# A change to a kernel

A Trainium2 kernel in raw Bass. Each change is traced through the code before it is run; then its result is given, and at the end why.

## The inputs

From the reference program:

~~~python
D_MODEL = 1024
BATCH = 1
SEQ = 1024
DEPTH = 1
DEC_BATCH = 8
DEC_SEQ = 8
PAST_LEN = 4096
PAGE_SIZE = 128
MIX_W = D_MODEL
POOL_W = MIX_W // 2
POOL_WINDOWS = (2, 4, 8, 16)
N_POOL_GROUPS = len(POOL_WINDOWS)
POOL_GROUP_W = POOL_W // N_POOL_GROUPS
POOL_HIST = max(POOL_WINDOWS) - 1
N_HEADS = 8
V_DIM = (MIX_W - POOL_W) // N_HEADS
NOPE_DIM = 64
ROPE_DIM = 32
Q_LORA = D_MODEL // 4
KV_LORA = D_MODEL // 4
IN_W = POOL_W + Q_LORA + KV_LORA + ROPE_DIM
D_FF = 4 * D_MODEL
N_MOD = 6
ROPE_BASE = 10000.0
EPS = 1e-6
Q_BLOCK = 128
SOFTMAX_SCALE = 1.0 / math.sqrt(NOPE_DIM + ROPE_DIM)
NEG_INF = -1e30
kernel_name = "hymba_pool_mla_adaln_decode_step"
_drawn_inputs = setup_inputs
def setup_inputs(seed: int = 0) -> dict:
    key = jax.random.key(seed)
    ks = jax.random.split(key, 32)
    f32 = jnp.float32
    n_pages = PAST_LEN // PAGE_SIZE
    n_used = DEC_BATCH * n_pages
    n_phys = n_used + n_used // 4
    nrm = lambda k, shape, s: jax.random.normal(k, shape, f32) * s
    page_table = jax.random.permutation(ks[0], n_phys)[:n_used].reshape(DEC_BATCH, n_pages).astype(jnp.int32)
    return {
        "x_prompt": nrm(ks[1], (BATCH, SEQ, D_MODEL), 1.0),
        "x_sample": nrm(ks[2], (DEC_BATCH, DEC_SEQ, D_MODEL), 1.0),
        "cache_latent": nrm(ks[3], (DEPTH, n_phys, PAGE_SIZE, KV_LORA), 1.0),
        "cache_krope": nrm(ks[4], (DEPTH, n_phys, PAGE_SIZE, ROPE_DIM), 1.0),
        "state_pool": nrm(ks[5], (DEPTH, DEC_BATCH, POOL_HIST, POOL_W), 1.0),
        "page_table": page_table,
        "c_prompt": nrm(ks[6], (BATCH, D_MODEL), 1.0),
        "c_sample": nrm(ks[7], (DEC_BATCH, D_MODEL), 1.0),
        "w_mod": nrm(ks[8], (DEPTH, D_MODEL, N_MOD * D_MODEL), 0.5 * D_MODEL ** -0.5),
        "b_mod": nrm(ks[9], (DEPTH, N_MOD * D_MODEL), 0.02),
        "g_mix": 1.0 + nrm(ks[10], (DEPTH, D_MODEL), 0.05),
        "w_in": nrm(ks[11], (DEPTH, D_MODEL, IN_W), D_MODEL ** -0.5),
        "g_q": 1.0 + nrm(ks[12], (DEPTH, Q_LORA), 0.05),
        "w_uq": nrm(ks[13], (DEPTH, Q_LORA, N_HEADS, NOPE_DIM + ROPE_DIM), Q_LORA ** -0.5),
        "g_kv": 1.0 + nrm(ks[14], (DEPTH, KV_LORA), 0.05),
        "w_uk": nrm(ks[15], (DEPTH, KV_LORA, N_HEADS, NOPE_DIM), KV_LORA ** -0.5),
        "w_uv": nrm(ks[16], (DEPTH, KV_LORA, N_HEADS, V_DIM), KV_LORA ** -0.5),
        "w_pool": nrm(ks[17], (DEPTH, N_POOL_GROUPS, POOL_GROUP_W, POOL_GROUP_W), POOL_GROUP_W ** -0.5),
        "pool_scale": 1.0 + nrm(ks[18], (DEPTH, POOL_W), 0.1),
        "w_out": nrm(ks[19], (DEPTH, MIX_W, D_MODEL), MIX_W ** -0.5),
        "g_mlp": 1.0 + nrm(ks[20], (DEPTH, D_MODEL), 0.05),
        "w_up": nrm(ks[21], (DEPTH, D_MODEL, D_FF), D_MODEL ** -0.5),
        "w_down": nrm(ks[22], (DEPTH, D_FF, D_MODEL), D_FF ** -0.5),
        "g_final": 1.0 + nrm(ks[23], (D_MODEL,), 0.05),
    }
def setup_inputs(seed=0):
    import zlib
    import numpy as np
    out = dict(_drawn_inputs(seed))
    spreads = {}
    factors = {'cache_latent': 8.0,
     'cache_krope': 8.0,
     'g_q': 8.0,
     'w_uk': 2.96,
     'pool_scale': 3.03,
     'g_mlp': 2.741}
    for name, (base, spread) in spreads.items():
        noise = np.random.default_rng([zlib.crc32(name.encode()), seed]).standard_normal(out[name].shape)
        drawn = base * np.exp(spread * noise) if base else spread * noise
        out[name] = __import__('jax').numpy.asarray(drawn.astype(out[name].dtype))
    for name, factor in factors.items():
        out[name] = (out[name] * factor).astype(out[name].dtype)
    return out
~~~

## The kernel

This version passes the check below. Parts that the changes do not touch are left out, as marked.

~~~python
from contextlib import ExitStack
import concourse.bass as bass
from concourse import mybir
F32 = mybir.dt.float32
F32R = mybir.dt.float32r
I32 = mybir.dt.int32
U32 = mybir.dt.uint32
ALU = mybir.AluOpType
ACT = mybir.ActivationFunctionType
AX_X = mybir.AxisListType.X
RMAX = bass.bass_isa.ReduceOp.max
P = 128
D = 1024
KD = D // P
TP = 1024
PT = TP // P
NB, NS = 8, 8
# ... lines 18 to 21 left out
DN, DR, DV = 64, 32, 64
DQ = DN + DR
C = 256
CC = C // P
# ... lines 26 to 29 left out
PADL = 16
FF = 4096
FG = 4
PAGES = 32
# ... lines 34 to 43 left out
UNITS = [("rope", 0)] + [("latents", n) for n in range(9)] + [("rope", 1)] + [("latents", n) for n in range(9, 16)]
# ... lines 45 to 49 left out
class Chain:
    def __init__(self, eng, sem, settle=None):
        self.eng, self.sem, self.n, self.loop, self.settle = eng, sem, 0, None, settle
    def __call__(self, ins):
        ins.then_inc(self.sem, 1)
        self.n += 1
        self.eng.wait_ge(self.sem, self.n if self.loop is None else self.loop[0] * self.loop[1] + self.n)
# ... lines 57 to 64 left out
def build(nc, x_p, x_s, cache_lat, cache_kr, state, table, c_p, c_s, w_mod, b_mod, g_mix, w_in, g_q, w_uq,
# ... lines 66 to 70 left out
    def sem(name):
        if name not in sems:
            sems[name] = ctx.enter_context(nc.semaphore(name))
        return sems[name]
# ... lines 75 to 110 left out
    idx = sm("idx", [P, NB, 5], U32)
# ... lines 112 to 196 left out
    s_sb = (at("s_sb0", [P, PAGES + 1, 64], F32, X0),
            at("s_sb1", [P, PAGES + 1, 64], F32, R0 + 90112))
    q_cur = at("q_cur", [P, CC, 2 * 64], F32R, X0 + 24832)
    qr_cur = at("qr_cur", [P, 4, 2 * 64], F32R, X0 + 25856)
    latn = at("latn", [P, CC, TS], F32, X0 + 27904)
    latn_c = at("latn_c", [P, CC, NS], F32, X0 + 28416)
    krn_c = at("krn_c", [DR, NS], F32, X0 + 28480)
    idx_c = at("idx_c", [P, 2, 5], U32, X0 + 28512)
# ... lines 205 to 207 left out
    srd = at("srd", [64, 1], F32, X0 + 29344)
    o_b = at("o_b", [64, C], F32, X0 + 29376)
    s_lo = at("s_lo", [P, 2, 256], F32, X0 + 30400)
    lat_new = at("lat_new", [NS, 2, C], F32, X0 + 32448)
    sn_lo = at("sn_lo", [NS, 64], F32, X0 + 34496)
    wuv_all = at("wuv_all", [P, CC, H * DV], F32, R0)
    page = at("page", [P, 2, PAGES, C], F32, R0)
    pkr = at("pkr", [P, 2, PAGES, DR], F32, R0 + 65536)
# ... lines 216 to 238 left out
    psa = ctx.enter_context(nc.psum_tensor("psa", [P, 8 * 512], F32))
    def bank(i):
        return psa[:, 512 * i:512 * i + 512]
# ... lines 242 to 244 left out
    def norm_act(act, x_ready, between):
# ... lines 246 to 266 left out
        act.activation(hhi[:, :, TP:T], sqb[:, 0, :, PL:PL + TS], ACT.Copy).then_inc(sem("n_hi"), 1)
# ... lines 268 to 279 left out
    def norm_dve(v, chain, ready):
        for b, (c0, N) in blocks():
# ... lines 282 to 285 left out
            v.tensor_tensor(s[:, 0, :N], s[:, 0, :N], s[:, 1, :N], ALU.add).then_inc(sem("n_sum"), 1)
# ... lines 287 to 290 left out
        for b, (c0, N) in blocks():
            n = PL if b == 2 else N
            for c in range(KD):
                v.scalar_tensor_tensor(out=sqb[:, b % 2, c, :n], in0=xT[:, c, c0:c0 + n], scalar=A1[:, c, 0:1],
                                       in1=rrb[:, b, :n], op0=ALU.mult, op1=ALU.mult).then_inc(sem("n_t"), 1)
# ... lines 296 to 310 left out
    def add_square(v, n, slot, k, acc, sqc):
        v.wait_ge(sem("n_sq"), 3 + 8 * (k - 1) + n + 1)
        v.tensor_tensor(acc[:, :], acc[:, :], sqc[:, slot, :], ALU.add).then_inc(sem("n_add"), 1)
    def mod_matmuls(pe, w, out, chunks=range(KD)):
# ... lines 315 to 324 left out
    def _(sp):
# ... lines 326 to 332 left out
        for q in range(4):
            with nc.allow_non_contiguous_dma(reason="page numbers"):
                sp.dma_start(ptab[q:q + 4 * PAGES - 3:4, :], table.rearrange("b g -> g b")).then_inc(sem("table_in"), 16)
# ... lines 336 to 372 left out
        sp.dma_start(pool_s[:, 0:HIST - NS, :], state[:, NS:HIST, :]).then_inc(sem("stored"), 16)
        sp.wait_ge(sem("latents"), TT)
# ... lines 375 to 380 left out
        for b in range(NB):
            sp.dma_start(pool_s[b, HIST - NS:HIST, :], hist_s[b * NS:b * NS + NS, :]).then_inc(sem("stored"), 16)
# ... lines 383 to 406 left out
        with sp.Fori(0, NB // 2) as i:
            for u in range(2):
                sp.wait_ge(sem("pv5"), 4 * (2 * i + u) + 4)
                sp.dma_start(lat_new[:, u, :], lat_s[bass.ds((2 * i + u) * NS, NS), :]).then_inc(sem(f"new_in{u}"), 16)
# ... lines 411 to 413 left out
        with sp.Fori(0, KD // 2) as i:
            for u in range(2):
                sp.wait_ge(sem("wo_split"), 2 * i + u + 1)
                sp.dma_start(wraw[:, u, :].rearrange("p (k n) -> p k n", k=KD),
                             w_out3[:, :, bass.ds((2 * i + u) * P, P)]).then_inc(sem(f"wo_in{u}"), 16)
        w_up3 = w_up.rearrange("(k p) n -> p k n", p=P)
        with sp.Fori(0, FF // (FG * P)) as i:
            for j, (kind, f) in enumerate(MLP_JOBS):
                sp.wait_ge(sem("w_split"), 8 * i + j + 1)
                if kind == "up":
                    sp.dma_start(wraw[:, j % 2, :].rearrange("p (k n) -> p k n", k=KD),
                                 w_up3[:, :, bass.ds((FG * i + f) * P, P)]).then_inc(sem(f"w_in{j % 2}"), 16)
                else:
                    sp.dma_start(wraw[:, j % 2, :], w_down[bass.ds((FG * i + f) * P, P), :]).then_inc(sem(f"w_in{j % 2}"), 16)
# ... lines 428 to 435 left out
    def _(g):
        def settle():
            g.sem_inc(sem("settled"), 1)
        chain = Chain(g, sem("pool_chain"), settle)
        def split(hi, lo, src):
            chain(g.tensor_scalar(hi, src, 1.0, 0.0, ALU.mult, ALU.add))
# ... lines 442 to 472 left out
        g.sem_inc(sem("wuk_split"), 1)
        g.sem_inc(sem("cat_done"), 2)
        def store_heads(i, u, w, after):
# ... lines 476 to 478 left out
            settle()
            rows, cols = slice(u * DV, u * DV + DV), slice(w * 512, w * 512 + 512)
            hi, lo = hhi[rows, bass.ds(4 + i, 1), cols], hlo[rows, bass.ds(4 + i, 1), cols]
# ... lines 482 to 484 left out
            settle()
        def split_wuk(hh):
            g.wait_ge(sem("wuk_in"), 16 * (hh + 1))
            g.wait_ge(sem("k_mm"), 2 * hh + 1)
            settle()
            split(wuk_hi[:, :, :], wuk_lo[:, :, :], wuk_raw[:, :, :]).then_inc(sem("wuk_split"), 1)
        def split_v(hh, slot, q):
            if q == 0:
                g.wait_ge(sem("pv_mm"), 2 * hh + 2)
                settle()
            src = v_all[:, 2 * q:2 * q + 2, bass.ds(hh * DV, DV)]
# ... lines 496 to 501 left out
        def heads(i, last):
            for u in range(2):
                hh = 2 * i + u
                more = not (last and u)
                for t in range(PT):
                    n = (t + 1) * P
                    g.wait_ge(sem("rden"), 8 * hh + t + 1)
                    settle()
                    g.tensor_scalar(prob[:, t % 2, :n], prob[:, t % 2, :n], rden[:, t % 2:t % 2 + 1], 1.0,
                                    ALU.mult, ALU.mult).then_inc(sem("p_ready"), 1)
# ... lines 512 to 517 left out
                if more:
                    split_v(hh + 1, 1 - u, 3)
                    g.wait_ge(sem("v_split"), 4 * hh + 8)
                store_heads(i, u, 1, 8)
        with g.Fori(0, H // 2 - 1) as i:
            chain.enter(i, 2 * (1 + 4 + 2))
            heads(i, False)
            chain.leave(H // 2 - 1)
        heads(H // 2 - 1, True)
        barrier(g, 3)
# ... lines 528 to 558 stand in the diff
        with g.Fori(0, KD // 2) as i:
            chain.enter(i, 2)
            for u in range(2):
                g.wait_ge(sem(f"wo_in{u}"), 16 * i + 16)
                g.wait_ge(sem("wo_mm"), 2 * i + u + 1)
# ... lines 564 to 571 stand in the diff
                g.wait_ge(sem(f"w_in{j % 2}"), 64 * i + 16 * (j // 2 + 1))
                if kind == "up":
                    g.wait_ge(sem("up_mm"), 4 * i + f + 1)
                    hi, lo = wr_hi[:, f % 2, :], wr_lo[:, f % 2, :]
                else:
                    if f == 0:
                        g.wait_ge(sem("down_mm"), 8 * i + 1)
                    hi, lo = wd_hi[:, f, :], wd_lo[:, f, :]
                settle()
                split(hi, lo, wraw[:, j % 2, :]).then_inc(sem("w_split"), 1)
            chain.leave(FF // (FG * P))
    @block.tensor
    def _(pe):
# ... lines 585 to 629 left out
        for t in range(TT):
            n = tile_rows(t)
            if t >= 2:
                pe.wait_ge(sem("latents"), t - 1)
            if t % 3 == 0:
                pe.wait_ge(sem("h_ready"), t // 3 + 1)
            for c in range(KD):
                if t == 0 and c % 2 == 0:
                    pe.wait_ge(sem("split"), c // 2 + 1)
                for q, (x, w) in enumerate(products(hhi, hlo, wv_hi, wv_lo)):
                    for half, (w0, w1) in enumerate(((0, C), (C, WT))):
# ... lines 641 to 644 left out
        for m in range(NG):
            pe.wait_ge(sem("split"), 5 + m)
            if m == 1:
                pe.wait_ge(sem("hist_ev"), 1)
                pe.wait_ge(sem("latents"), TT)
# ... lines 650 to 653 left out
            for c in range(KD):
                for q, (w, x) in enumerate(products(wh, wl, hhi, hlo)):
# ... lines 656 to 660 left out
        for t in range(TT):
            n = tile_rows(t)
            pe.wait_ge(sem("latents"), t + 1)
# ... lines 664 to 671 left out
            pe.transpose(bank(5 + t % 2)[0:DR, 0:n], krot[:n, t, :], ident[:n, :n]).then_inc(sem("turned"), 1)
# ... lines 673 to 722 left out
        pe.sem_inc(sem("q_turned"), 1)
        pe.sem_inc(sem("k_mm"), 1)
        pe.sem_inc(sem("pv_mm"), 4)
# ... lines 726 to 741 left out
        def scores(hh, t):
# ... lines 743 to 745 left out
            for k0 in range(0, n, 512):
                k1 = min(n, k0 + 512)
                for q, (a, x) in enumerate(products(qT_hi, qT_lo, kT_hi, kT_lo)):
# ... lines 749 to 764 left out
        def values(hh, u, w):
# ... lines 766 to 769 left out
            for j in range(4 * w + 4):
                c0 = max(0, j - 4 * w) * P
                for q, x in enumerate((ptb_hi, ptb_lo)):
# ... lines 773 to 775 left out
        def heads(i, last):
            for u in range(2):
# ... lines 778 to 800 left out
                pe.sem_inc(sem("settled"), 1)
# ... lines 802 to 810 left out
        for h in range(H):
            for c in range(CC):
                mm = pe.transpose(bank(h // 2)[0:DN, (h % 2) * C + c * P:(h % 2) * C + c * P + P],
# ... lines 814 to 828 left out
        pe.sem_inc(sem("pv5"), 8)
        pe.sem_inc(sem("s_done"), 1)
        pe.sem_inc(sem("s5_mm"), 3)
        def turn_unit(b, u, turns, unit):
            kind, n = UNITS[unit]
            if kind == "latents" and n % 4 == 0:
                pe.wait_ge(sem(f"page_in{u}{n // 4}"), turns)
            pe.wait_ge(sem("t_lo"), 18 * b + unit + 1)
            for k in range(4):
                if kind == "rope":
                    r = 16 * n + 4 * k
                    src = pkr[:, u, r:r + 4, :].rearrange("p r c -> p (r c)")
                else:
                    src = page[:, u, 2 * n + k // 2, (k % 2) * P:(k % 2) * P + P]
                mm = pe.transpose(bank(unit % 3)[:, k * P:k * P + P], src, ident[:, :])
            mm.then_inc(sem("t_mm"), 1)
        def key_scores(b, n):
            pe.wait_ge(sem("t_lo"), 18 * b + max(UNITS.index(("latents", n)), UNITS.index(("rope", n // 8))) + 4)
            if n % 2 == 0:
                pe.wait_ge(sem("s_add"), 8 * b + n // 2 + 1)
            for r in range(2):
                tile = 2 * n + r
                out = bank(3 + n // 2 % 2)[:, (n % 2 * 2 + r) * P:(n % 2 * 2 + r) * P + P]
                kr = slice((tile // 4 % 4) * P, (tile // 4 % 4) * P + P)
                for c in range(CC):
                    cols = slice((2 * r + c) * P, (2 * r + c) * P + P)
                    pe.matmul(out, lr_hi[:, n % 3, cols], q_cur[:, c, :], start=(c == 0), stop=False)
                    pe.matmul(out[:, 0:64], lr_lo[:, n % 3, cols], q_cur[:, c, 0:64], start=False, stop=False)
                pe.matmul(out, kr_hi[:, kr], qr_cur[:, tile % 4, :], start=False, stop=False)
                mm = pe.matmul(out[:, 0:64], kr_lo[:, kr], qr_cur[:, tile % 4, 0:64], start=False, stop=True)
# ... lines 859 to 882 stand in the diff
            pe.sem_inc(sem("settled"), 1)
# ... lines 884 to 916 stand in the diff
            rows = slice((h % 2) * DV, (h % 2) * DV + DV)
            for c in range(CC):
                mm = pe.matmul(bank(6)[rows, h // 2 * TS:h // 2 * TS + TS], wuv_all[:, c, h * DV:h * DV + DV],
                               oT[:, c, h, :, :].rearrange("p b s -> p (b s)"), start=(c == 0), stop=(c == CC - 1))
        mm.then_inc(sem("at_mm"), 1)
        pe.wait_ge(sem("at_lo"), 1)
        def gemm(wh, wl, x_hi, x_lo, banks, chunks):
            for c in range(chunks):
                for q, (w, x) in enumerate(products(wh(c), wl(c), x_hi, x_lo)):
                    for b, (c0, N) in blocks():
                        mm = pe.matmul(bank(banks + b)[:, :N], w, x[:, c, c0:c0 + N],
                                       start=(c == 0 and q == 0), stop=(c == chunks - 1 and q == 2))
            return mm
        pe.sem_inc(sem("wo_mm"), 2)
        with pe.Fori(0, KD // 2) as i:
            for u in range(2):
                pe.wait_ge(sem("wo_split"), 2 * i + u + 3)
# ... lines 934 to 942 left out
        pe.sem_inc(sem("up_mm"), 2)
        pe.sem_inc(sem("down_mm"), 1)
        def group(i, last):
            for f in range(FG):
                pe.wait_ge(sem("w_split"), 8 * i + MLP_JOBS.index(("up", f)) + 3)
# ... lines 948 to 957 left out
            for n in range(KD):
# ... lines 959 to 962 left out
                def down_of(c):
                    if n == 0:
                        pe.wait_ge(sem("w_split"), 8 * i + MLP_JOBS.index(("down", c)) + 3)
# ... lines 966 to 992 left out
    def _(act):
        chain = Chain(act, sem("act_chain"))
        act.wait_ge(sem("c_copied"), 1)
        act.activation(cE[:, :, :], cT[:, :, :], ACT.Exp, scale=-1.0).then_inc(sem("c_exp"), 1)
        def mod_row(n):
# ... lines 998 to 1000 left out
            act.activation(modrow[:, n % 2, :], bank(4 + n % 2)[0:9, :], ACT.Copy).then_inc(sem("mod_row"), 1)
# ... lines 1002 to 1004 left out
        for t in range(TT):
            n = tile_rows(t)
            act.wait_ge(sem("tile_turned"), 2 * t + 1)
            act.activation(xT[:, 0:4, t * P:t * P + n],
                           bank(2 * (t % 2)).rearrange("p (k n) -> p k n", k=4)[:, :, 0:n], ACT.Copy)\
# ... lines 1010 to 1019 left out
        act.activation(ue_s[:, :, :, 0:HIST],
                       bank(7)[:, 0:NG * NB * HIST].rearrange("p (g b t) -> p g b t", g=NG, b=NB), ACT.Copy)\
# ... lines 1022 to 1042 left out
        for t in range(TT):
# ... lines 1044 to 1050 left out
            act.activation(kr_dst, bank(5 + t % 2)[0:DR, 0:n], ACT.Copy).then_inc(sem("turned_hi"), 1)
        act.wait_ge(sem("hist_back"), 1)
        act.wait_ge(sem("split"), 10)
        act.activation(hist_p[:, :], bank(4)[0:HIST, :], ACT.Copy).then_inc(sem("hist_new"), 1)
# ... lines 1055 to 1079 left out
        act.activation(kT_hi[DN:DQ, :], krr[DN:DQ, 0:TP], ACT.Copy).then_inc(sem("kr_hi"), 1)
        act.sem_inc(sem("exp"), 2)
        def q_hi(hh):
            for w in range(2):
                act.wait_ge(sem("q_turned"), 2 * hh + w + 2)
                act.activation(qT_hi[:, 512 * w:512 * w + 512], bank(4 + w)[0:DQ, :], ACT.Copy).then_inc(sem("q_hi"), 1)
        def k_hi(hh):
            for w in range(2):
                act.wait_ge(sem("k_mm"), 2 * hh + w + 2)
                act.activation(kT_hi[0:DN, 512 * w:512 * w + 512], bank(6 + w)[0:DN, :], ACT.Copy)\
                   .then_inc(sem("k_hi"), 1)
        def turned_hi(hh, t, group):
            for j0 in range(0, t + 1, 4):
                nb = min(j0 + 4, t + 1) - j0
# ... lines 1094 to 1096 left out
                act.activation(ptb_hi[:, j0:j0 + nb, (t % 4) * P:(t % 4) * P + P],
                               bank(PT_BANKS[group % 3])[:, 0:nb * P].rearrange("p (k n) -> p k n", k=nb), ACT.Copy)\
# ... lines 1099 to 1101 left out
        def out_lo(hh, w):
            act.wait_ge(sem("pv_mm"), 2 * hh + w + 5)
            act.wait_ge(sem("o_sum"), 2 * hh + w + 1)
            act.activation(o_lo[:, w, :], bank(2 + w)[DV:P, :], ACT.Copy).then_inc(sem("o_lo_done"), 1)
        def heads(i, last):
            for u in range(2):
                hh = 2 * i + u
                group = 0
                for t in range(PT):
# ... lines 1111 to 1117 left out
                    if t == 4:
                        act.wait_ge(sem("mod_mm"), hh + 5)
                        act.activation(modrow[:, 0, :], bank(2)[0:9, :], ACT.Copy).then_inc(sem("mod_row"), 1)
# ... lines 1121 to 1134 left out
        for k in range(4):
            act.wait_ge(sem("wukT_mm"), k + 1)
            act.activation(wukT[:, 2 * k:2 * k + 2, :], bank(k)[0:DN, :].rearrange("p (h c) -> p h c", h=2), ACT.Copy)\
               .then_inc(sem("wukT_ev"), 1)
        act.wait_ge(sem("qsT_ev"), 1)
        for q in range(4):
            ev = act.activation(qr4[q * DR:q * DR + DR, :], qsT[DN:DQ, :], ACT.Copy)
        chain(ev)
        act.activation(qr_hl[:, :, 0:64].rearrange("p b (h s) -> p b h s", h=H),
                       qr4[:, :].rearrange("p (h b s) -> p b h s", h=H, b=NB), ACT.Copy).then_inc(sem("qr_hi"), 1)
        for c in range(CC):
            act.wait_ge(sem("ql_mm"), c + 1)
            act.activation(q_hl[:, c, :, 0:64].rearrange("p b (h s) -> p b h s", h=H),
                           bank(5 + c).rearrange("p (h b s) -> p b h s", h=H, b=NB), ACT.Copy).then_inc(sem("ql_hi"), 1)
        barrier(act, 4)
        def fix_q(b):
            act.wait_ge(sem("s_done"), b + 1)
            for c in range(CC):
                act.activation(q_cur[:, c:c + 1, :], q_hl[:, c, bass.ds(b, 1), :].bitcast(F32), ACT.Copy)
            for q in range(4):
                rows = slice(q * DR, q * DR + DR)
                act.activation(qr_cur[rows, q:q + 1, :], qr_hl[rows, bass.ds(b, 1), :].bitcast(F32), ACT.Copy)
            act.activation(latn_c[:, :, :], latn[:, :, bass.ds(b * NS, NS)], ACT.Copy)
            act.activation(krn_c[:, :], krn[:, bass.ds(b * NS, NS)], ACT.Copy).then_inc(sem("q_set"), 1)
        def unit_hi(b, unit):
            kind, n = UNITS[unit]
            act.wait_ge(sem("t_mm"), 18 * b + unit + 1)
            if kind == "rope":
# ... lines 1163 to 1167 left out
            act.activation(dst, bank(unit % 3), ACT.Copy).then_inc(sem("t_hi"), 1)
        def scores_lo(b, q):
            act.wait_ge(sem("s5_mm"), 16 * b + 2 * q + 5)
            act.wait_ge(sem("s_add"), 8 * b + q + 1)
            act.activation(s_lo[:, q % 2, :].rearrange("p (k n) -> p k n", k=4),
                           bank(3 + q % 2).rearrange("p (k n) -> p k n", k=4)[:, :, 64:128], ACT.Copy)\
               .then_inc(sem("s5_lo"), 1)
        def exponentials(b, u, k):
            r0, r1 = EXP_PARTS[k]
            act.wait_ge(sem("sub5"), 3 * b + k + 1)
            act.activation(s_sb[u][:, r0:r1, :], s_sb[u][:, r0:r1, :], ACT.Exp, scale=SCALE).then_inc(sem("exp5"), 1)
        def phase(b, u, a, w):
            nb = b + 1
            if not a:
                for k in range(3):
                    exponentials(b, u, k)
                return
            fix_q(nb)
            for unit, (kind, n) in enumerate(UNITS):
                unit_hi(nb, unit)
                if kind == "latents" and n >= 3 and n % 2:
                    scores_lo(nb, (n - 3) // 2)
                if w and kind == "latents" and 1 <= n <= 3:
# ... lines 1191 to 1202 stand in the diff
        act.dma_start(xT[:, :, :].rearrange("p k t -> p (k t)"), x_scr).then_inc(sem("x_back"), 16)
        act.activation(hhi[:, 4:8, TP:T], bank(6)[:, 0:4 * TS].rearrange("p (k n) -> p k n", k=4), ACT.Copy)\
           .then_inc(sem("at_hi"), 1)
        with act.Fori(0, KD // 2) as i:
            for u in range(2):
                n = 2 * i + u
                act.wait_ge(sem("wo_ev"), n + 3)
                square(act, n, u, 1, sqc1, xT[:, bass.ds(n, 1), :])
        for b, (c0, N) in blocks():
            act.wait_ge(sem("n_total"), 3 + b + 1)
# ... lines 1213 to 1215 left out
        act.activation(hhi[:, :, TP:T], zs[:, :, :], ACT.Copy).then_inc(sem("n_hi"), 1)
# ... lines 1217 to 1220 left out
        def group(i, last):
# ... lines 1222 to 1229 left out
            if last:
                for n in range(KD):
# ... lines 1232 to 1234 left out
                    act.activation(xT[:, n, :], xT[:, n, :], ACT.Copy, scale=vecT[:, V_FIN + n:V_FIN + n + 1])\
# ... lines 1236 to 1244 left out
        for t in range(TT):
# ... lines 1246 to 1249 left out
            act.activation(yst[:n, t % 4, 0:512], bank(2 * (t % 2))[:n, :], ACT.Copy, scale=rr2[:n, 2 * t:2 * t + 1])\
               .then_inc(sem("left"), 1)
    @block.vector
    def _(v):
        chain = Chain(v, sem("dve_chain"))
        tt = v.tensor_tensor
# ... lines 1256 to 1259 left out
        v.tensor_copy(mask_new[:, :], cst[0:NS, K_NEW:K_NEW + 64])
# ... lines 1261 to 1267 left out
        for j in range(5):
            v.tensor_scalar(idx[:, :, j], pf[:, :], 16.0 if j < 4 else 4.0, cst[:, K_OFF + j:K_OFF + j + 1], ALU.mult, ALU.add)
# ... lines 1270 to 1272 left out
        tt(siluT[:, :, :], cT[:, :, :], cE[:, :, :], ALU.mult).then_inc(sem("silu"), 1)
        def modulate(n0, src):
            rows = slice(n0, n0 + 4)
            return tt(modT[:, rows, 0:9], src[:, 0:36].rearrange("p (m n) -> p m n", m=4),
                      vecT[:, rows].unsqueeze(2).to_broadcast([P, 4, 9]), ALU.add)
# ... lines 1278 to 1287 left out
        def scaled(A, m, g):
            chain(v.tensor_scalar_add(A[:, :, :], modT[:, m:m + KD, 0:9], 1.0))
            chain(tt(A[:, :, :], A[:, :, :], vecT[:, g:g + KD].unsqueeze(2).to_broadcast([P, KD, 9]), ALU.mult))
# ... lines 1291 to 1298 left out
        def rotate(out, x, cos, sin, t1, t2, shape):
            h = DR // 2
            tt(t1, x, cos.to_broadcast(shape) if shape else cos, ALU.mult)
            tt(t2[..., 0:h], x[..., h:], sin[..., 0:h].to_broadcast(shape[:-1] + [h]) if shape else sin[..., 0:h], ALU.mult)
            chain(tt(t2[..., h:], x[..., 0:h], sin[..., h:].to_broadcast(shape[:-1] + [h]) if shape else sin[..., h:],
                     ALU.mult))
            return tt(out, t1, t2, ALU.add)
        for t in range(TT):
# ... lines 1307 to 1310 left out
            v.scalar_tensor_tensor(out=cqn[:n, t, :], in0=left[:n, 0:C], scalar=rsq[:n, t, 0:1], in1=gq_b[:n, :],
                                   op0=ALU.mult, op1=ALU.mult)
            v.scalar_tensor_tensor(out=lat[:n, t, :], in0=right[:n, 0:C], scalar=rsq[:n, t, 1:2], in1=gkv_b[:n, :],
                                   op0=ALU.mult, op1=ALU.mult)
            rotate(krot[:n, t, :], right[:n, C:C + DR], rope[:n, 0, t, :], rope[:n, 1, t, :], kt1[:n, :], kt2[:n, :], None)\
                .then_inc(sem("latents"), 1)
        def pool_raw(g):
# ... lines 1318 to 1323 left out
            for k in range(g + 1):
                s = 1 << k
                a, a_s = bufs[k % 2]
                first = 2 * s - 1
# ... lines 1328 to 1336 left out
            first = d[:, PADL:2 * PADL]
            chain(tt(first, have[0][:, PADL:2 * PADL], cnt[:, g, :], ALU.mult))
            tt(first, first, src[:, PADL:2 * PADL], ALU.subtract).then_inc(sem("d_raw"), 1)
# ... lines 1340 to 1359 left out
        for t in range(TT):
# ... lines 1361 to 1365 left out
            rotate(x, x, rope[:n, 0:1, t, :], rope[:n, 1:2, t, :],
                   qrt[:n, 0, :].rearrange("p (h d) -> p h d", h=H), qrt[:n, 1, :].rearrange("p (h d) -> p h d", h=H),
                   [n, H, DR]).then_inc(sem("q_rotated"), 1)
# ... lines 1369 to 1374 left out
        def pool_out(g):
            for b, (c0, N) in blocks():
                v.wait_ge(sem("pool_hi"), 3 * g + b + 1)
                v.scalar_tensor_tensor(out=hlo[:, g, c0:c0 + N], in0=bank(U_BANKS[g % 2][b])[:, 0:N],
                                       scalar=vecT[:, V_POOL + g:V_POOL + g + 1], in1=hhi[:, g, c0:c0 + N].bitcast(F32),
                                       op0=ALU.mult, op1=ALU.subtract).then_inc(sem("pool_lo"), 1)
# ... lines 1381 to 1389 left out
        tt(kT_lo[DN:DQ, :], krr[DN:DQ, 0:TP], kT_hi[DN:DQ, :].bitcast(F32), ALU.subtract).then_inc(sem("kr_lo"), 1)
        v.sem_inc(sem("pt_lo"), 3)
        v.sem_inc(sem("o_sum"), 2)
        def q_lo(hh):
            for w in range(2):
                cols = slice(512 * w, 512 * w + 512)
                v.wait_ge(sem("q_hi"), 2 * hh + w + 1)
                tt(qT_lo[:, cols], bank(4 + w)[0:DQ, :], qT_hi[:, cols].bitcast(F32), ALU.subtract).then_inc(sem("q_lo"), 1)
        def k_lo(hh):
            for w in range(2):
                cols = slice(512 * w, 512 * w + 512)
                v.wait_ge(sem("k_hi"), 2 * hh + w + 1)
                tt(kT_lo[0:DN, cols], bank(6 + w)[0:DN, :], kT_hi[0:DN, cols].bitcast(F32), ALU.subtract)\
                    .then_inc(sem("k_lo"), 1)
        def turned_lo(hh, t, group):
            for j0 in range(0, t + 1, 4):
                nb = min(j0 + 4, t + 1) - j0
                cols = slice((t % 4) * P, (t % 4) * P + P)
                v.wait_ge(sem("pt_hi"), 12 * hh + group + 1)
                tt(ptb_lo[:, j0:j0 + nb, cols],
                   bank(PT_BANKS[group % 3])[:, 0:nb * P].rearrange("p (k n) -> p k n", k=nb),
                   ptb_hi[:, j0:j0 + nb, cols].bitcast(F32), ALU.subtract).then_inc(sem("pt_lo"), 1)
# ... lines 1412 to 1416 left out
        def out_sum(hh, u, w):
            v.wait_ge(sem("o_lo_done"), 2 * hh + w + 1)
            v.wait_ge(sem("cat_done"), 2 * hh + w + 1)
            tt(o_sum[u * DV:u * DV + DV, w, :], bank(2 + w)[0:DV, :], o_lo[:, w, :], ALU.add).then_inc(sem("o_sum"), 1)
        def heads(i, last):
            for u in range(2):
                hh = 2 * i + u
                group = 0
                for t in range(PT):
# ... lines 1426 to 1429 left out
                    v.tensor_scalar(nmx[:, s], mx[:, s], -SCALE, 0.0, ALU.mult, ALU.add).then_inc(sem("neg"), 1)
# ... lines 1431 to 1444 left out
                tt(modT[:, bass.ds(16 + 4 * hh, 4), 0:9], bank(2)[:, 0:36].rearrange("p (m n) -> p m n", m=4),
                   vecT[:, bass.ds(16 + 4 * hh, 4)].unsqueeze(2).to_broadcast([P, 4, 9]), ALU.add)\
# ... lines 1447 to 1458 left out
        tt(latn[:, :, :], latT_hi[:, :, TP:T].bitcast(F32), latT_lo[:, :, TP:T].bitcast(F32), ALU.add)
        v.memset(qr_cur[:, :, :].bitcast(F32), 0.0)
        v.wait_ge(sem("qr_hi"), 1)
        tt(qr_hl[:, :, 64:128].rearrange("p b (h s) -> p b h s", h=H),
           qr4[:, :].rearrange("p (h b s) -> p b h s", h=H, b=NB),
           qr_hl[:, :, 0:64].bitcast(F32).rearrange("p b (h s) -> p b h s", h=H), ALU.subtract)
        for c in range(CC):
            v.wait_ge(sem("ql_hi"), c + 1)
            tt(q_hl[:, c, :, 64:128].rearrange("p b (h s) -> p b h s", h=H),
               bank(5 + c).rearrange("p (h b s) -> p b h s", h=H, b=NB),
               q_hl[:, c, :, 0:64].bitcast(F32).rearrange("p b (h s) -> p b h s", h=H), ALU.subtract)
        barrier(v, 4)
        v.sem_inc(sem("t_lo"), 3)
        v.sem_inc(sem("s_add"), 2)
        v.sem_inc(sem("sn_add"), 1)
        def unit_lo(b, unit):
            kind, n = UNITS[unit]
            v.wait_ge(sem("t_hi"), 18 * b + unit + 1)
            hi, lo = (kr_hi[:, :], kr_lo[:, :]) if kind == "rope" else (lr_hi[:, n % 3, :], lr_lo[:, n % 3, :])
# ... lines 1478 to 1485 stand in the diff
            return s_sb[u][:, :, :].rearrange("p r c -> p c r")
# ... lines 1487 to 1493 stand in the diff
            v.reduce_max(smx[:, :], keys_last(u), axis=AX_X).then_inc(sem("s_max"), 1)
        def minus_max(b, u, k):
            if k == 0:
                v.wait_ge(sem("s_top"), b + 1)
            r0, r1 = EXP_PARTS[k]
            tt(s_sb[u][:, r0:r1, :], s_sb[u][:, r0:r1, :], smb[:, :].unsqueeze(1).to_broadcast([P, r1 - r0, 64]),
               ALU.subtract).then_inc(sem("sub5"), 1)
# ... lines 1501 to 1546 stand in the diff
           ALU.subtract).then_inc(sem("at_lo"), 1)
        def spread_gate(m):
            chain(v.tensor_copy(gate_s[:, :, :].rearrange("p k (b s) -> p k b s", b=NB),
                                modT[:, m:m + KD, 1:9].unsqueeze(3).to_broadcast([P, KD, NB, NS])))
        def residual(banks, n, m):
            x = xT[:, bass.ds(n, 1), :] if not isinstance(n, int) else xT[:, n:n + 1, :]
            gate = modT[:, bass.ds(n + m, 1), 0:1] if not isinstance(n, int) else modT[:, n + m:n + m + 1, 0:1]
            gs = gate_s[:, bass.ds(n, 1), :] if not isinstance(n, int) else gate_s[:, n:n + 1, :]
            chain(tt(tmp_s[:, :].unsqueeze(1), bank(banks + 2)[:, PL:PL + TS].unsqueeze(1), gs, ALU.mult))
            tt(x[:, :, TP:T], x[:, :, TP:T], tmp_s[:, :].unsqueeze(1), ALU.add)
            for b, (c0, N) in blocks():
                w = PL if b == 2 else N
                last = v.scalar_tensor_tensor(out=x[:, :, c0:c0 + w], in0=bank(banks + b)[:, 0:w].unsqueeze(1),
# ... lines 1560 to 1571 stand in the diff
                n = 2 * i + u
                v.wait_ge(sem("wo_mm"), n + 3)
                v.wait_ge(sem("wo_ev"), n + 2)
                residual(3 * u, n, M_G1).then_inc(sem("wo_ev"), 1)
                add_square(v, n, u, 1, acc1, sqc1)
            chain.leave(KD // 2)
        spread_gate(M_G2)
        v.wait_ge(sem("wo_ev"), 2 + KD)
        v.sem_inc(sem("g_sq"), 2)
        v.sem_inc(sem("down_ev"), 2)
# ... lines 1582 to 1585 left out
        def scale_x(c):
            if c >= 3:
                v.wait_ge(sem("h_ready"), 3 + c - 2)
            v.scalar_tensor_tensor(out=z[:, c % 3, :], in0=xT[:, c, 0:TP], scalar=A2[:, c, 0:1], in1=rr1[:, 0:TP],
                                   op0=ALU.mult, op1=ALU.mult).then_inc(sem("n_t"), 1)
        scale_x(0)
        v.wait_ge(sem("n_hi"), 26)
        tt(hlo[:, :, TP:T], zs[:, :, :], hhi[:, :, TP:T].bitcast(F32), ALU.subtract)
        for c in range(KD):
# ... lines 1595 to 1597 left out
            v.scalar_tensor_tensor(out=hlo[:, c, 0:TP], in0=z[:, c % 3, :], scalar=modT[:, M_SH2 + c, 0:1],
                                   in1=hhi[:, c, 0:TP].bitcast(F32), op0=ALU.add, op1=ALU.subtract)\
             .then_inc(sem("h_ready"), 1)
        def group(i, last):
            for f in range(FG):
                for b, (c0, N) in blocks():
                    k = 3 * f + b
                    v.wait_ge(sem("relu"), 12 * i + k + 1)
                    tt(gt[:, k % 2, 0:N], rt[:, k % 2, 0:N], rt[:, k % 2, 0:N], ALU.mult).then_inc(sem("g_sq"), 1)
                    v.wait_ge(sem("g_hi"), 12 * i + k + 1)
                    v.wait_ge(sem("g_sq"), 12 * i + k + 3)
                    tt(g_lo[:, f, c0:c0 + N], gt[:, k % 2, 0:N], g_hi[:, f, c0:c0 + N].bitcast(F32), ALU.subtract)\
# ... lines 1610 to 1628 left out
        for t in range(TT):
# ... lines 1630 to 1633 left out
            v.tensor_scalar(yst[:n, t % 4, 512:], bank(2 * (t % 2) + 1)[:n, :], rr2[:n, 2 * t:2 * t + 1], 1.0,
                            ALU.mult, ALU.mult).then_inc(sem("right"), 1)
# ... lines 1636 to 1647 left out
def _constants():
# ... lines 1649 to 1653 left out
    out[:NS, K_NEW:K_NEW + 64] = np.where(np.arange(NS)[:, None] <= np.arange(64)[None, :] % NS, 0.0, NEG)
    inv = np.power(np.float32(10000.0), -np.arange(0, DR, 2, dtype=np.float32) / np.float32(DR)).astype(np.float32)
    for t in range(TT):
        pos = (t * P + p if t < PT else PAGES * P + p % NS).astype(np.float32)
        ang = (pos[:, None] * inv[None, :]).astype(np.float32)
        cos, sin = np.cos(ang), np.sin(ang)
        out[:, K_COS + t * DR:K_COS + t * DR + DR] = np.concatenate([cos, cos], 1)
        out[:, K_SIN + t * DR:K_SIN + t * DR + DR] = np.concatenate([-sin, sin], 1)
    for g, w in enumerate(WINDOWS):
# ... lines 1663 to 1667 left out
def kernel(**inputs):
# ... lines 1669 to 1673 left out
    for name, shape in list(_SHAPES.items()) + [("consts", (P, K_ALL))]:
        a = _constants() if name == "consts" else np.ascontiguousarray(inputs[name]).reshape(shape)
        arrays[f"in_{name}"] = a
        args.append(nc.dram_tensor(f"in_{name}", a.shape, mybir.dt.from_np(a.dtype), kind="ExternalInput").ap())
    for name, shape, _ in _OUTS:
        args.append(nc.dram_tensor(f"out_{name}", shape, F32, kind="ExternalOutput").ap())
    for name, shape in _SCRATCH():
        args.append(nc.dram_tensor(name, shape, F32, kind="Internal").ap())
# ... lines 1682 to 1684 left out
~~~

## The check

Each version is built for the chip and then run in the instruction-level simulator with its race detector on. The run must end, and the outputs must be finite and agree with the reference within bounds. A version can fail by a data race, a semaphore race, a deadlock, NaN or inf, wrong values, a read of memory that it has not written, or a refusal by the build. The simulator fills memory that was never written with NaN and refuses most reads of bytes that still belong to an earlier tile. The race detector takes semaphore waits and drains, with what follows from them, as order. Queue order serves between TensorE's matmuls and transposes, except in the row-tile case below; on another engine it does not order a compute instruction's write after an earlier compute instruction's read, whatever the distance. It also counts as data races, when nothing orders them, two engines on one PSUM bank and 32-partition quadrant, reads included; two matmuls from different row tiles of one tiling mode into one bank and quadrant; and two Pool instructions in which different Q7 cores both read or both write the same 16 partitions, the cores being counted from each operand's start partition. A wait on an engine's compute instruction covers its earlier compute instructions. Most reads of SBUF or PSUM bytes last written under another tensor's name are refused, padding included.

## Change 1, to the kernel above

~~~diff
--- before.py
+++ after.py
@@ -528,31 +528,30 @@
         barrier(g, 4)
         lat_rows = cache_lat.rearrange("n (q r) c -> (n q) (r c)", r=8)
         kr_rows = cache_kr.rearrange("n (q r) c -> (n q) (r c)", r=32)
-        def gather(b, u):
-            g.wait_ge(sem("pv5"), 4 * b + 1)
-            settle()
-            chain(g.tensor_copy(idx_c[:, u:u + 1, :], idx[:, bass.ds(b, 1), :]))
-            g.indirect_dma_start(pkr[:, u, :, :].rearrange("p r c -> p (r c)"), None, kr_rows,
-                                 bass.IndirectOffsetOnAxis(idx_c[:, u, 4:5], 0)).then_inc(sem(f"pkr_in{u}"), 16)
-            for j in range(4):
-                if j:
-                    g.wait_ge(sem("pv5"), 4 * b + j + 1)
-                    settle()
+        def gather(b, u, chunks):
+            for j in chunks:
+                g.wait_ge(sem("pv5"), 4 * b + j + 1)
+                settle()
+                if j == 0:
+                    chain(g.tensor_copy(idx_c[:, u:u + 1, :], idx[:, bass.ds(b, 1), :]))
+                    g.indirect_dma_start(pkr[:, u, :, :].rearrange("p r c -> p (r c)"), None, kr_rows,
+                                         bass.IndirectOffsetOnAxis(idx_c[:, u, 4:5], 0)).then_inc(sem(f"pkr_in{u}"), 16)
                 g.indirect_dma_start(page[:, u, 8 * j:8 * j + 8, :].rearrange("p r c -> p (r c)"), None, lat_rows,
                                      bass.IndirectOffsetOnAxis(idx_c[:, u, j:j + 1], 0)).then_inc(sem(f"page_in{u}{j}"), 16)
         def maxima(b):
             g.wait_ge(sem("s_max"), b + 1)
             settle()
             g.partition_all_reduce(smb[:, :], smx[:, :], P, RMAX).then_inc(sem("s_top"), 1)
-        gather(0, 0)
-        gather(1, 1)
+        gather(0, 0, range(4))
+        gather(1, 1, range(4))
+        maxima(0)
         with g.Fori(0, NB // 2 - 1) as i:
             chain.enter(i, 2)
             for u in range(2):
-                maxima(2 * i + u)
-                gather(2 * i + u + 2, u)
+                gather(2 * i + u + 2, u, (0, 1))
+                maxima(2 * i + u + 1)
+                gather(2 * i + u + 2, u, (2, 3))
             chain.leave(NB // 2 - 1)
-        maxima(NB - 2)
         maxima(NB - 1)
         barrier(g, 5)
         g.sem_inc(sem("wo_split"), 2)
@@ -564,8 +563,9 @@
                 settle()
                 split(wr_hi[:, u, :], wr_lo[:, u, :], wraw[:, u, :]).then_inc(sem("wo_split"), 1)
             chain.leave(KD // 2)
+        g.wait_ge(sem("wo_split"), 2 + KD)
+        g.sem_inc(sem("w_split"), 2)
         g.wait_ge(sem("wo_mm"), 2 + KD)
-        g.sem_inc(sem("w_split"), 2)
         with g.Fori(0, FF // (FG * P)) as i:
             chain.enter(i, 8)
             for j, (kind, f) in enumerate(MLP_JOBS):
@@ -859,24 +859,29 @@
             mm.then_inc(sem("s5_mm"), 1)
         def new_keys(b):
             pe.wait_ge(sem("sn_add"), b + 1)
+            if b_runs:
+                pe.wait_ge(sem("s_sum"), b)
+            out = bank(7)[0:NS, 3 * P:4 * P]
             for c in range(CC):
-                pe.matmul(bank(5)[0:NS, 0:P], latn_c[:, c, :], q_cur[:, c, :].bitcast(F32), start=(c == 0), stop=False)
-            pe.matmul(bank(5)[0:NS, 0:P], krn_c[:, :], qr_cur[0:DR, 0, :].bitcast(F32), start=False, stop=True)\
+                pe.matmul(out, latn_c[:, c, :], q_cur[:, c, :].bitcast(F32), start=(c == 0), stop=False)
+            pe.matmul(out, krn_c[:, :], qr_cur[0:DR, 0, :].bitcast(F32), start=False, stop=True)\
               .then_inc(sem("s_done"), 1)
         def times_latents(b, u, turns, tiles):
+            out = bank(6 - u)[0:64, 0:C]
             for r in tiles:
                 for k, (r0, _) in enumerate(EXP_PARTS):
                     if r == r0:
                         pe.wait_ge(sem("exp5"), 3 * b + k + 1)
                 if r < PAGES:
-                    mm = pe.matmul(bank(6)[0:64, 0:C], s_sb[u][:, r, :], page[:, u, r, :], start=(r == 0), stop=False)
+                    mm = pe.matmul(out, s_sb[u][:, r, :], page[:, u, r, :], start=(r == 0), stop=False)
                 else:
                     pe.wait_ge(sem(f"new_in{u}"), turns)
-                    mm = pe.matmul(bank(6)[0:64, 0:C], s_sb[u][0:NS, r, :], lat_new[:, u, :], start=False, stop=True)
+                    mm = pe.matmul(out, s_sb[u][0:NS, r, :], lat_new[:, u, :], start=False, stop=True)
                 if r in (7, 15, 23, PAGES):
                     mm.then_inc(sem("pv5"), 1)
-        def sums(b):
+        def sums(b, made):
             pe.wait_ge(sem("s_sum"), b + 1)
+            pe.wait_ge(sem("sn_add"), made + 2)
             pe.matmul(bank(7)[0:64, 0:2], ssum[:, :], ones[:, 0:2], start=True, stop=True).then_inc(sem("l_mm"), 1)
         def turn_out(b):
             pe.wait_ge(sem("o_b"), b + 1)
@@ -884,33 +889,44 @@
             for c in range(CC):
                 mm = pe.transpose(bank(7)[:, P + 64 * c:P + 64 * c + 64], o_b[:, c * P:c * P + P], ident[0:64, 0:64])
             mm.then_inc(sem("oT_mm"), 1)
-        def phase(b, u, a_turns, v_turns):
+        HEAD = 22
+        def phase(b, u, a_turns, prev_turns):
             nb = b + 1
-            if a_turns is not None:
-                pe.wait_ge(sem(f"pkr_in{1 - u}"), a_turns)
-                for unit, (kind, n) in enumerate(UNITS):
-                    turn_unit(nb, 1 - u, a_turns, unit)
-                    if unit == 0:
-                        pe.wait_ge(sem("q_set"), nb + 1)
-                    if kind == "latents" and n >= 1:
-                        key_scores(nb, n - 1)
-                    if v_turns is not None and kind == "latents" and 4 <= n < 15:
-                        times_latents(b, u, v_turns, range(3 * (n - 4), 3 * (n - 4) + 3))
-                        if n == 14:
-                            sums(b)
-                key_scores(nb, 15)
-                new_keys(nb)
-            else:
-                times_latents(b, u, v_turns, range(PAGES + 1))
-                sums(b)
-            if v_turns is not None:
-                turn_out(b)
+            for unit, (kind, n) in enumerate(UNITS):
+                if unit == 0:
+                    pe.wait_ge(sem(f"pkr_in{1 - u}"), a_turns)
+                turn_unit(nb, 1 - u, a_turns, unit)
+                if unit == 0:
+                    pe.wait_ge(sem("q_set"), nb + 1)
+                if kind == "latents" and n >= 1:
+                    key_scores(nb, n - 1)
+                if prev_turns is not None:
+                    if unit <= 4:
+                        first = HEAD + 2 * unit + (unit > 0)
+                        times_latents(b - 1, 1 - u, prev_turns, range(first, first + 2 + (unit == 0)))
+                    if unit == 4:
+                        sums(b - 1, b)
+                    if unit == 6:
+                        turn_out(b - 1)
+                if b_runs and kind == "latents" and 4 <= n < 15:
+                    times_latents(b, u, None, range(2 * (n - 4), 2 * (n - 4) + 2))
+            key_scores(nb, 15)
+            new_keys(nb)
+        b_runs = False
         phase(-1, 1, 16, None)
+        b_runs = True
+        phase(0, 0, 16, None)
         with pe.Fori(0, NB // 2 - 1) as i:
-            phase(2 * i, 0, 16 * i + 16, 16 * i + 16)
             phase(2 * i + 1, 1, 16 * i + 32, 16 * i + 16)
-        phase(NB - 2, 0, 16 * (NB // 2), 16 * (NB // 2))
-        phase(NB - 1, 1, None, 16 * (NB // 2))
+            phase(2 * i + 2, 0, 16 * i + 32, 16 * i + 16)
+        turns = 16 * (NB // 2)
+        times_latents(NB - 2, 0, turns, range(HEAD, PAGES + 1))
+        sums(NB - 2, NB - 1)
+        times_latents(NB - 1, 1, turns, range(11))
+        turn_out(NB - 2)
+        times_latents(NB - 1, 1, turns, range(11, PAGES + 1))
+        sums(NB - 1, NB - 1)
+        turn_out(NB - 1)
         barrier(pe, 5)
         pe.wait_ge(sem("wuv_in"), 16)
         for h in range(H):
@@ -1191,12 +1207,12 @@
                     exponentials(b, u, n - 1)
             scores_lo(nb, 7)
             act.wait_ge(sem("s_done"), nb + 2)
-            act.activation(sn_lo[:, :], bank(5)[0:NS, 64:128], ACT.Copy).then_inc(sem("sn_lo_done"), 1)
+            act.activation(sn_lo[:, :], bank(7)[0:NS, 3 * P + 64:4 * P], ACT.Copy).then_inc(sem("sn_lo_done"), 1)
         phase(-1, 1, True, False)
+        phase(0, 0, True, True)
         with act.Fori(0, NB // 2 - 1) as i:
-            phase(2 * i, 0, True, True)
             phase(2 * i + 1, 1, True, True)
-        phase(NB - 2, 0, True, True)
+            phase(2 * i + 2, 0, True, True)
         phase(NB - 1, 1, False, True)
         barrier(act, 5)
         act.wait_ge(sem("at_mm"), 1)
@@ -1478,8 +1494,8 @@
             tt(lo, bank(unit % 3), hi.bitcast(F32), ALU.subtract).then_inc(sem("t_lo"), 1)
         def scores_add(b, u, q):
             v.wait_ge(sem("s5_lo"), 8 * b + q + 1)
-            if q == 0:
-                v.wait_ge(sem("pv5"), 4 * b + 4)
+            if q in (0, 6):
+                v.wait_ge(sem("pv5"), 4 * b + (3 if q == 0 else 4))
             tt(s_sb[u][:, 4 * q:4 * q + 4, :], bank(3 + q % 2).rearrange("p (k n) -> p k n", k=4)[:, :, 0:64],
                s_lo[:, q % 2, :].rearrange("p (k n) -> p k n", k=4), ALU.add).then_inc(sem("s_add"), 1)
         def keys_last(u):
@@ -1487,7 +1503,7 @@
         def end_of_scores(b, u):
             chain(v.memset(s_sb[u][:, PAGES, :], NEG))
             v.wait_ge(sem("sn_lo_done"), b + 1)
-            chain(tt(s_sb[u][0:NS, PAGES, :], bank(5)[0:NS, 0:64], sn_lo[:, :], ALU.add))
+            chain(tt(s_sb[u][0:NS, PAGES, :], bank(7)[0:NS, 3 * P:3 * P + 64], sn_lo[:, :], ALU.add))
             tt(s_sb[u][0:NS, PAGES, :], s_sb[u][0:NS, PAGES, :], mask_new[:, :], ALU.add).then_inc(sem("sn_add"), 1)
             v.wait_ge(sem("sn_add"), b + 2)
             v.wait_ge(sem("s_add"), 8 * b + 10)
@@ -1501,46 +1517,48 @@
         def sums(b, u):
             v.wait_ge(sem("exp5"), 3 * b + 3)
             v.reduce_sum(ssum[:, :], keys_last(u), axis=AX_X).then_inc(sem("s_sum"), 1)
-        def normalise(b):
+        def normalise(b, u):
             v.wait_ge(sem("l_mm"), b + 1)
             chain(v.reciprocal(srd[:, :], bank(7)[0:64, 0:1]))
             v.wait_ge(sem("pv5"), 4 * b + 12)
-            v.tensor_scalar(o_b[:, :], bank(6)[0:64, 0:C], srd[:, :], 1.0, ALU.mult, ALU.mult).then_inc(sem("o_b"), 1)
+            v.tensor_scalar(o_b[:, :], bank(6 - u)[0:64, 0:C], srd[:, :], 1.0, ALU.mult, ALU.mult).then_inc(sem("o_b"), 1)
         def keep_out(b):
             v.wait_ge(sem("oT_mm"), b + 1)
             for c in range(CC):
                 v.tensor_copy(oT[:, c, :, bass.ds(b, 1), :],
                               bank(7)[:, P + 64 * c:P + 64 * c + 64].rearrange("p (h o s) -> p h o s", h=H, o=1))
-        def phase(b, u, a, w):
+        def phase(b, u, prev):
             nb = b + 1
-            if a:
-                for unit, (kind, n) in enumerate(UNITS):
-                    unit_lo(nb, unit)
-                    if kind == "latents" and n >= 3 and n % 2:
-                        scores_add(nb, 1 - u, (n - 3) // 2)
-                    if w and kind == "latents" and n <= 2:
-                        minus_max(b, u, n)
-                    if w and kind == "latents" and n == 6:
-                        sums(b, u)
-            else:
-                for k in range(3):
-                    minus_max(b, u, k)
-                sums(b, u)
-            if w:
-                normalise(b)
-            if a:
-                scores_add(nb, 1 - u, 7)
-                end_of_scores(nb, 1 - u)
-            if w:
-                keep_out(b)
-        phase(-1, 1, True, False)
+            for unit, (kind, n) in enumerate(UNITS):
+                unit_lo(nb, unit)
+                if kind == "latents" and n >= 3 and n % 2:
+                    scores_add(nb, 1 - u, (n - 3) // 2)
+                if b_runs and kind == "latents" and n <= 2:
+                    minus_max(b, u, n)
+                if prev and unit == 5:
+                    normalise(b - 1, 1 - u)
+                if prev and unit == 7:
+                    keep_out(b - 1)
+                if b_runs and unit == 8:
+                    sums(b, u)
+            scores_add(nb, 1 - u, 7)
+            end_of_scores(nb, 1 - u)
+        b_runs = False
+        phase(-1, 1, False)
+        b_runs = True
+        phase(0, 0, False)
         with v.Fori(0, NB // 2 - 1) as i:
             chain.enter(i, 2 * 3)
-            phase(2 * i, 0, True, True)
-            phase(2 * i + 1, 1, True, True)
+            phase(2 * i + 1, 1, True)
+            phase(2 * i + 2, 0, True)
             chain.leave(NB // 2 - 1)
-        phase(NB - 2, 0, True, True)
-        phase(NB - 1, 1, False, True)
+        for k in range(3):
+            minus_max(NB - 1, 1, k)
+        normalise(NB - 2, 0)
+        sums(NB - 1, 1)
+        keep_out(NB - 2)
+        normalise(NB - 1, 1)
+        keep_out(NB - 1)
         barrier(v, 5)
         v.wait_ge(sem("at_hi"), 1)
         tt(hlo[:, 4:8, TP:T], bank(6)[:, 0:4 * TS].rearrange("p (k n) -> p k n", k=4), hhi[:, 4:8, TP:T].bitcast(F32),
@@ -1560,12 +1578,12 @@
                                               scalar=gate, in1=x[:, :, c0:c0 + w], op0=ALU.mult, op1=ALU.add)
             return last
         spread_gate(M_G1)
-        v.wait_ge(sem("x_back"), 16)
         v.sem_inc(sem("wo_ev"), 2)
         v.sem_inc(sem("n_add"), 2)
         scaled(A2, M_SC2, V_MLP)
         v.wait_ge(sem("at_mm"), 1)
         chain(v.memset(acc1[:, :], 0.0))
+        v.wait_ge(sem("x_back"), 16)
         with v.Fori(0, KD // 2) as i:
             chain.enter(i, 2)
             for u in range(2):
~~~

### Trace

1. Hunks in order.
- Pool `gather` takes `chunks`; it touches `idx_c`, `pkr`, `page`, `pv5`, `pkr_in`, `page_in`. `maxima(b+1)` now sits between chunks (0,1) and (2,3).
- Pool `w_split` += 2 moves ahead of the `wo_mm` wait and behind `wo_split >= 10`.
- PE `new_keys` moves from bank 5 to bank 7 columns 384:512, with an added wait on `s_sum`.
- PE `times_latents` alternates banks 6 and 5 (`bank(6 - u)`); `sums` gains a wait on `sn_add`.
- PE `phase`: tiles 0..21 of batch b run in phase b, tiles 22..32 in phase b+1; a new tail follows.
- ACT reads `sn_lo` from bank 7; its loop is re-rolled.
- DVE `scores_add` waits at q=0 and q=6; `end_of_scores` reads bank 7; `normalise` reads bank 6-u; new phase and tail.
- DVE `x_back` wait moves below `scaled(A2...)` and `memset(acc1)`.

2. Tile coverage. Units 0..4 give `first` = 22, 25, 27, 29, 31 with lengths 3, 2, 2, 2, 2, so 22..32. For n = 4..14, `range(2*(n-4), ...)` gives 0..21. All 33 tiles run once. `pv5` gets r=7 and r=15 in phase b, then r=23 and r=32 at units 0 and 4 of phase b+1, before batch b+1 starts at unit 5. The order of increments is unchanged: after batch b it is 8+4b+4.

3. Turn counts. i=0: `phase(1,1,32,16)` loads batch 2 (second use of slot 0, 32) and finishes batch 0 (`new_in0` 16). `phase(2,0,32,16)` loads batch 3 and finishes batch 1. i=2: phases 5 and 6 use 64 and 48, loading batches 6 and 7 and finishing 4 and 5. The tail uses 64. All agree.

4. Could the Pool order deadlock? At bb=0, `gather(2,0,(0,1))` waits `pv5` 9 and 10, met by batch 0's r=7 and r=15 in phase 0. `maxima(1)` waits `s_max` 2, at the end of DVE phase 0. Chunks 2 and 3 wait 11 and 12, met at units 0 and 4 of phase 1. PE needs chunk 2 at latents 8 (unit 9) and chunk 3 at latents 12. Phase 1's `minus_max` needs `s_top` 2, which precedes chunk 2. Last trip bb=5: `maxima(6)`, then `gather(7)` waits up to 32, met in phase 6; `maxima(7)` follows. No cycle. One chain call per u matches `chain.enter(i, 2)`. `idx_c[:, u]` is rewritten only after `pv5` shows that batch b-2 used its pages, so its DMAs had ended.

5. `s_sb` reuse. `scores_add(nb, 1-u, 0)` waits `pv5 >= 4*nb+3`: batch nb-2 is past r=23, and q=0..5 write tiles 0..23. q=6 waits for 4*nb+4, all of it. Does the earlier `reduce_sum` of that buffer on DVE come first by more than queue order? PE `new_keys` in the previous phase waits `s_sum`, and r=23 follows it on PE, so `pv5` carries the order. Closed.

6. PE/DVE waits in a middle phase b. PE unit 4 `sums(b-1, b)` waits `s_sum >= b` and `sn_add >= b+2`, both from phase b-1. `l_mm` feeds `normalise` at DVE unit 5; its `pv5` target 4(b-1)+12 = 4b+8 is reached at PE unit 4. PE `turn_out` at unit 6 waits `o_b`, and `keep_out` at DVE unit 7 waits `oT_mm`. DVE unit 4 `scores_add` needs PE unit 0 and `key_scores(0)`, `key_scores(1)`. No cycle. DVE chain calls per phase: two in `end_of_scores`, one in `normalise`, so `2 * 3` holds.

7. Banks 5 and 6. Batch b+1 starts in the bank of batch b-1 at unit 5 of phase b+1; `turn_out(b-1)` waited `o_b` in phase b, after the DVE read. Bank 5 is no longer read by ACT for `sn_lo`. Accumulation stays whole because nothing else starts a group in that bank between its tiles.

8. Bank 7 in the loop. It holds the sums (0:2), the turned output (128:256) and new keys (384:512). The Trainium skill's PSUM page guards by bank and quadrant, so disjoint columns do not help. `new_keys(b+1)` in phase b waits `s_sum >= b+1`; DVE runs `keep_out(b-1)` at unit 7 and `sums(b, u)` at unit 8, so the wait covers the `keep_out` read. ACT's `sn_lo` read follows `s_done`, and DVE's read follows `sn_lo_done`. PE `sums` in the next phase waits `sn_add >= made + 2`, covering both. `sums` to reciprocal to `turn_out` is ordered by `l_mm` and `o_b`. The loop is clean.

9. Bank 7 in the tail. PE order: `sums(6, 7)`, `times_latents(7, 1, 64, range(11))`, `turn_out(6)`, `times_latents(..., range(11, 33))`, `sums(7, 7)`. DVE order: three `minus_max`, `normalise(6, 0)`, `sums(7, 1)`, `keep_out(6)`, `normalise(7, 1)`. Here `sums(NB - 1, 1)` stands before `keep_out(NB - 2)`, the reverse of the loop. Is `keep_out(6)`'s read of `bank(7)[:, P + 64 * c:...]` ordered before PE's write to `bank(7)[0:64, 0:2]` in `sums(7, 7)`?
- `s_sum >= 8` is posted by `v.reduce_sum`, ahead of `keep_out(6)`, so it does not cover it.
- `sn_add >= 9` was met by batch 7's `end_of_scores` in phase 6.
- The `exp5` waits up to 24 come from ACT, which waits `sub5`, posted by the `minus_max` calls, earlier still.
- `new_in1` comes from SP waiting on `pv5`, which PE posts.
- The copies in `keep_out` carry no increment; the next DVE increment after them is `o_b` of `normalise(7)`, which itself waits `l_mm` 8, posted by the very matmul in question.
Nothing orders the read before the write. PE writes partitions 0..63 while DVE reads all 128, so bank 7 is shared in quadrants 0 and 1. The distance of 22 matmuls is not order.

10. `ssum` in the tail: `normalise(6)` waits `l_mm` 7 before `sums(7)` rewrites it. `o_b` and `srd`: `normalise(7)` follows `keep_out(6)`'s wait on `oT_mm`. These close.

11. `w_split`: `wo_split >= 10` means that all eight splits have read `wraw`, so SP's first two MLP loads are safe. PE needs at least 3, so the early 2 releases nothing there. `wr_hi` is still guarded by `wo_mm >= 10`.

12. `x_back`: `scaled` uses `modT` and `vecT`, and the memset touches `acc1`; `residual`, the first printed DVE use of `xT` here, is inside the loop after the wait. ACT's `square` needs `wo_ev >= 3`, so it follows a residual. PE's lines on `wo_ev` are left out. The address of `acc1` is left out too; no fault is seen.

13. Weighing: synchronisation makes no cycle, and values and slots agree. The one fault is in step 9: in the epilogue the last `sums` matmul on PE and DVE's `keep_out(6)` share bank 7 with no wait between them. The detector judges by waits, so it should be reported whatever the timing. Forecast: a data race on PSUM bank 7.

Verdict before the run: it fails with a data race (chance of passing: 5 in 100).

### Result

The version failed with a data race.

~~~text
PsumBankConflict: PSUM bank conflict (core 0): PE WRITE(psa) and the earlier DVE READ(psa) both use PSUM bank 7, partitions 0-31, and nothing orders them: the earlier instruction is DVE instruction #929 and engine PE is only synchronized with DVE instructions through #927.
Prior Instruction I-9820 : DVE TensorCopy out=[dt.float32@oT_142_set+560:[[1024, 128], [64, 8], [1, 8]]] in=[dt.float32@psa_set+3776:[[4096, 128], [1, 64]]] 
Current Instruction I-5098 :  PE Matmult wait:S[sn_add]>=9 out=[dt.float32@psa_set+3584:[[4096, 64], [1, 2]]] in=[dt.float32@ones_52_set:[[128, 128], [1, 2]], dt.float32@ssum_153_set:[[64, 128], [1, 64]]] start_tensor_calc=True stop_tensor_calc=True tile_size=(128, 64) tile_position=(0, 0)  update:S[l_mm]++1
~~~

## Trying a fix

Step 9 of the trace found this fault. DVE instruction #929, its input at psa+3776 in bank 7, is the second copy of `keep_out(6)`; PE's `sums(7, 7)` matmul at psa+3584 is ordered only after #927, likely the `reduce_sum`. The repair must place the copies before `s_sum` 8.

~~~diff
--- before.py
+++ after.py
@@ -1556,6 +1556,6 @@
             minus_max(NB - 1, 1, k)
         normalise(NB - 2, 0)
+        keep_out(NB - 2)
         sums(NB - 1, 1)
-        keep_out(NB - 2)
         normalise(NB - 1, 1)
         keep_out(NB - 1)
~~~

The `s_sum` increment now follows both copies on DVE, so PE's existing wait for 8 covers their bank 7 reads, as in the loop. PE runs `turn_out(6)` before `sums(7, 7)`, so `keep_out(6)` can finish without `s_sum` 8 and no cycle forms. Counts and addresses stay. The remaining risk is a fault in the reordered MLP start, where some lines are left out; the printed waits show none. Chance of passing: 88 in 100.

The patched version passed the check.

The run confirms that the new order clears the race and that no second fault shows in the simulator; the patched version was not run on a chip. The patch cures the fault. It gives up the last `reduce_sum` before the wait on `oT_mm` 7. "The repair must place the copies before `s_sum` 8" is too strong: an increment on the second copy, awaited by PE before the last `sums` matmul, would order them too.

## Why change 1 failed

The rule is the check's: a wait on an engine's compute instruction covers its earlier compute instructions, not those that follow it. Before the change, `keep_out(NB - 2)` closed DVE's `phase(NB - 2, 0, True, True)`, ahead of `sums` in the phase for `NB - 1`, so the wait on `s_sum` 8 covered the copies.

The Trainium skill's PSUM page says a TensorE write and a VectorE read on one bank and quadrant at once collide, disjoint columns included, with error 1004 and wrong data. A run on a chip could show this if the two overlap in time; not run there.

The trace in hindsight. The forecast was right. Step 9 decided it: it went through PE's waits ahead of the last `sums` matmul and found `keep_out(6)` covered by none. It left out one of them, the wait on `o_b` 7 in `turn_out(6)`; `normalise(6)` posts that ahead of `keep_out(6)`, so it does not cover the copies either. Step 5 holds: r=23 at unit 0 of the next phase follows the wait on `s_sum` in `new_keys`, and the guard `b_runs` on that wait, which step 5 leaves out, is false only in phase -1, before any `reduce_sum` of `s_sb`. One clause of step 9 is false: the next DVE increment after the copies is that of `dve_chain` on the `reciprocal` of `normalise(7)`, not `o_b`; the reciprocal also follows the wait on `l_mm` 8, so the conclusion stands. The patched version's pass settles the doubts of steps 4, 6, 11 and 12 for the simulator; step 12 leaned in part on left-out lines for PE's `wo_ev` waits and the address of `acc1`.

To carry over. When a software-pipelined loop gets a hand-written tail, compare the order of its calls with the loop body's: a semaphore posted before a PSUM read does not cover that read, even if the other engine touches different columns of the bank.
